# A change to a kernel

A Trainium2 kernel in raw Bass. Each change is traced through the code before it is run; then its result is given, and at the end why.

## The inputs

From the reference program:

~~~python
D_MODEL = 1024
BATCH = 1
SEQ = 256
DEPTH = 1
GRID_W = 64
CTX_LEN = 256
N_MIXERS = 2
A_HEADS = 4
A_DK = 128
A_DV = 256
N_DIR = 2
CHUNK = 64
D_FF = 2816
EPS = 1e-6
A_PROJ = 2 * A_HEADS * A_DK + A_HEADS * A_DV + D_MODEL + 2 * N_DIR * A_HEADS
N_A = sum(1 for i in range(DEPTH) if i % N_MIXERS == 0)
N_B = DEPTH - N_A
DEPTH_2 = 2
N_A_LAYERS = DEPTH_2 // 2
N_B_LAYERS = DEPTH_2 - N_A_LAYERS
N_SUBLAYERS = 3
GLA_HEADS = 4
GLA_DK = D_MODEL // 2 // GLA_HEADS
GLA_DV = D_MODEL // GLA_HEADS
GLA_GATE_RANK = 16
GLA_TAU = 16.0
GLA_CHUNK = 64
MLA_HEADS = 8
QK_NOPE = 128
QK_ROPE = 64
V_HEAD = 128
KV_LORA = 256
Q_LORA = 384
ROPE_THETA = 10000.0
Q_BLOCK = 128
MAX_POS_OFFSET = 1024
_drawn_inputs = setup_inputs
def setup_inputs(seed=0):
    out = dict(first_inputs(seed))
    for name, value in second_inputs(seed + 1).items():
        if name != "x":
            out[name + "_2"] = value
    return out
def setup_inputs(seed=0):
    import zlib
    import numpy as np
    out = dict(_drawn_inputs(seed))
    spreads = {}
    factors = {'g_ffn': 3.145,
     'a_head_gain': 5.197,
     'f_b_conv': 8.0,
     'kv_cond_b_2': 8.0,
     'mla_g_q_2': 3.983}
    for name, (base, spread) in spreads.items():
        noise = np.random.default_rng([zlib.crc32(name.encode()), seed]).standard_normal(out[name].shape)
        drawn = base * np.exp(spread * noise) if base else spread * noise
        out[name] = __import__('jax').numpy.asarray(drawn.astype(out[name].dtype))
    for name, factor in factors.items():
        out[name] = (out[name] * factor).astype(out[name].dtype)
    return out
~~~

## The kernel

This version passes the check below. Parts that the changes do not touch are left out, as marked.

~~~python
import concourse.bass as bass
from concourse import mybir
from contextlib import ExitStack
import numpy as np
D, SEQ, FF = 1024, 256, 2816
P = 128
DT = D // P
FT = FF // P
HEADS, DK, DV, CHUNK = 4, 128, 256, 64
MLA_HEADS, ROPE, Q_LORA = 8, 64, 384
EPS = 1e-6
TILES = 16
CW = TILES * P
# ... lines 14 to 19 left out
N_CHUNKS = C_FFN[-1] + FFN_CHUNKS
EARLY = [C_FFN[1], C_GLA, C_FFN[2], C_FFN[3], C_FFN[4], C_KV + 1]
NORMAL = [c for c in range(N_CHUNKS) if c not in EARLY and c - 1 not in EARLY]
STREAM = list(range(N_CHUNKS))
# ... lines 24 to 28 left out
FIRST_MODS = 16
N_UNITS = N_MOD - FIRST_MODS
COND_UNITS = M_COND[0] - FIRST_MODS
RAW_SLOTS, HI_SLOTS = 5, 4
# ... lines 33 to 56 left out
def build(nc, w_stream, m_stream, w_gup, xT, ctxT, c_cols, c_row, c2_row, cols_d, const_d,
          pos_d, out_d):
    f32, f32r, i32 = mybir.dt.float32, mybir.dt.float32r, mybir.dt.int32
    ALU, ACT, AX = mybir.AluOpType, mybir.ActivationFunctionType, mybir.AxisListType
    LN_EXP = "natural_log_exp_and_others"
    ctx = ExitStack()
    with ctx:
# ... lines 64 to 66 left out
        def sem(name):
            if name not in sems:
                sems[name] = ctx.enter_context(nc.semaphore(name))
            return sems[name]
        raw = sb("raw", [P, RAW_SLOTS, CW])
# ... lines 72 to 75 left out
        X = sb("X", [P, 2, D])
        hh = sb("hh", [P, DT, 2, SEQ], f32r)
        hhi, hlo = hh[:, :, 0], hh[:, :, 1]
# ... lines 79 to 108 left out
        mrow = at("mrow", 4, [4, FIRST_MODS * P])
        hid_hi = at("hid_hi", 8, [P, FT, SEQ], f32r)
        hid_lo = at("hid_lo", 8 + FT, [P, FT, SEQ], f32r)
        XF = at("XF", 36, [P, DT, SEQ])
# ... lines 113 to 155 left out
        SQF = at("SQF", 52, [P, DT, SEQ])
# ... lines 157 to 167 left out
        banks = ctx.enter_context(nc.psum_tensor("bank", [P, 8, 512], f32))
        bank = [banks[:, b] for b in range(8)]
# ... lines 170 to 176 left out
        ident, ones = cst("ident"), cst("ones")
        cb2, crow = cst("sel"), cst("madd")
        s_raw = [sem(f"raw_loaded{j}") for j in range(RAW_SLOTS)]
        s_hi, s_lo, s_pe = sem("chunk_rounded"), sem("chunk_rest"), sem("chunk_used")
# ... lines 181 to 184 left out
        def w_hi(c, a, b):
            if c in EARLY or c - 1 in EARLY:
                return whx[:, int(c not in EARLY), a:b]
            return whi[:, hi_slot(c), a:b]
        def hi_free(c):
            if c in EARLY or c - 1 in EARLY:
                n = EARLY.index(c if c in EARLY else c - 1)
                return ((s_pe, C_FFN[0] + FT + 8), (s_pe, C_FFN[1] + FT + 8), (s_st, 3 * HEADS),
                        (s_pe, C_FFN[2] + FT + 8), (s_pv, MLA_HEADS), (s_pe, C_FFN[3] + FT + 8))[n]
            n = NORMAL.index(c) - HI_SLOTS
            return (s_pe, NORMAL[n] + 1) if n >= 0 else None
        def w_lo(c, a, b):
            return wlo[:, c % RAW_SLOTS, a:b]
        units, units_ahead = [0], {}
        THIRD = COND_UNITS + 2
        def unit_slot(u):
            return u % 2 if u < THIRD else (2, 0, 1)[(u - THIRD) % 3]
        def unit_ahead(u):
            return next((v for v in range(u - 1, -1, -1) if unit_slot(v) == unit_slot(u)),
                        COND_UNITS - 1 if u == THIRD else None)
        def unit_loads(u):
# ... lines 206 to 211 stand in the diff
            act.wait_ge(s_raw[c % RAW_SLOTS], 16 * (c // RAW_SLOTS + 1))
            if hi_free(c):
                act.wait_ge(*hi_free(c))
            nc.scalar.activation(w_hi(c, 0, CW), raw[:, c % RAW_SLOTS], ACT.Copy).then_inc(s_hi, 1)
        def act_half_split(act, c, half):
            if half == 0:
                act.wait_ge(s_raw[c % RAW_SLOTS], 16 * (c // RAW_SLOTS + 1))
                if hi_free(c):
                    act.wait_ge(*hi_free(c))
            a, b = half * D, half * D + D
            ins = nc.scalar.activation(w_hi(c, a, b), raw[:, c % RAW_SLOTS, a:b], ACT.Copy)
            if half:
                ins.then_inc(s_hi, 1)
        def dve_split(dve, c):
            if c >= N_CHUNKS:
                return
            units_ahead[c] = units[0]
            dve.wait_ge(s_hi, c + 1)
            nc.vector.tensor_tensor(w_lo(c, 0, CW), raw[:, c % RAW_SLOTS], w_hi(c, 0, CW).bitcast(f32),
                                    ALU.subtract).then_inc(s_lo, 1)
        def mm(out, lhsT, rhs, start):
            return nc.tensor.matmul(out, lhsT, rhs, start=start, stop=True, skip_group_check=True)
        def mm3(out, c, s, rhi, rlo, start):
            wh, wl = w_hi(c, s * P, (s + 1) * P), w_lo(c, s * P, (s + 1) * P)
            mm(out, wh, rhi, start)
            mm(out, wh, rlo, False)
            return mm(out, wl, rhi, False)
        def mm3w(out, c, w, hi, lo, start):
            wh, wl = w_hi(c, w, w + 512), w_lo(c, w, w + 512)
            mm(out, hi, wh, start)
            mm(out, hi, wl, False)
            return mm(out, lo, wh, False)
        def mm3p(out, c, k, hi, lo, start):
            out = out.rearrange("p (c m n) -> p c m n", c=2, m=2)
            wh, wl = [w.rearrange("p c (m k n) -> p c m k n", m=2, k=DT)[:, :, :, k]
                      for w in (whx if c in EARLY else whi[:, hi_slot(c):hi_slot(c) + 2], wlo[:, c % RAW_SLOTS:c % RAW_SLOTS + 2])]
            mm(out, hi, wh, start)
            mm(out, hi, wl, False)
            return mm(out, lo, wh, False)
        def mm2(out, c, s, both, start):
            mm(out, w_hi(c, s * P, (s + 1) * P), both.rearrange("p a n -> p (a n)"), start)
            return mm(out[:, 0:SEQ], w_lo(c, s * P, (s + 1) * P), both[:, 0], False)
        s_h = sem("input_tile_split")
        s_hhi = sem("input_tile_rounded")
        def pe_pair(pe, c, bk, hi=hhi, lo=hlo, last=True, wait=None, between=None):
            pe.wait_ge(s_lo, c + 1)
            for m in range(2):
                if m and between:
                    between()
                for k in range(DT):
                    if m == 0 and wait is not None:
                        pe.wait_ge(s_h, wait + k + 1)
# ... lines 264 to 278 stand in the diff
                for g in range(4):
                    k = k0 + g
                    ins = mm3w(o, c, g * 512, his[n](k), los[n](k), k == 0)
            ins.then_inc(s_pe, 1)
        s_yb = sem("out_group_ready")
        GROUPS = [(t, h) for t in range(2) for h in range(2)]
        def out_bank(t, h):
            return bank[2 * t + h][:]
# ... lines 287 to 291 left out
        def pe_out_chunk(pe, c, k0, hi, lo, first, fourth=None):
            for g in range(2):
                for t, h in GROUPS:
                    if fourth is not None and (t, h, g) == (1, 1, 0):
                        pe.wait_ge(*fourth)
                    ins = mm3w(out_bank(t, h), c, g * D + h * 512, tok(hi, k0 + g, t), tok(lo, k0 + g, t),
# ... lines 298 to 302 left out
        def pe_out_last(pe, c0, k0, hi, lo, order=TAIL, first=lambda: None, second=lambda: None, mid=None):
            for i, n in order:
                t, h = GROUPS[i]
# ... lines 306 to 318 left out
        def pe_out_long(pe, c0, k0, hi, lo, ready=lambda n: None, pre=lambda half: None):
            for i, n in LONG_TAIL:
                t, h = GROUPS[i]
                if (i, n) == (0, n):
                    pe.wait_ge(s_lo, c0 + n + 1)
# ... lines 324 to 326 left out
                for g in range(2):
                    k = k0 + 2 * n + g
                    ins = mm3w(out_bank(t, h), c0 + n, g * D + h * 512, tok(hi, k, t), tok(lo, k, t), False)
# ... lines 330 to 334 left out
        s_sq, s_stat, s_rstd, s_ln = sem("squares"), sem("mean_square"), sem("rstd"), sem("log_mean_square")
        NORMS = [8, 8] + [2] * 4 + [2] + [3]
        N_X1, N_CTX, N_GHEAD, N_KVL, N_QL = 0, 1, 2, 6, 7
        def sq(n):
            return SQF if n < N_KVL else SQL
        def act_squares(act, n, src, wait=None, table=True):
            if table:
                act.preload_act_table_set(LN_EXP)
            for j in range(NORMS[n]):
                if wait is not None:
                    act.wait_ge(*wait(j))
# ... lines 346 to 351 stand in the diff
                pe.wait_ge(s_ln, n)
            for j in range(NORMS[n]):
                pe.wait_ge(s_sq, before + j + 1)
                ins = mm(bank[7][:, (n % 2) * SEQ:(n % 2 + 1) * SEQ], ones, sq(n)[:, j], j == 0)
            ins.then_inc(s_stat, 1)
        def act_rstd(act, n, dim):
            act.wait_ge(s_stat, n + 1)
            if n:
                act.wait_ge(s_rstd, n)
            nc.scalar.activation(lnt[:], bank[7][:, (n % 2) * SEQ:(n % 2 + 1) * SEQ], ACT.Ln, bias=eps[:, 0:1],
                                 scale=1.0 / dim).then_inc(s_ln, 1)
            act.wait_ge(s_ln, n + 1)
# ... lines 364 to 368 left out
        def link(dve, ins):
            vsteps[0] += 1
            ins.then_inc(s_vstep, 1)
            dve.wait_ge(s_vstep, vsteps[0])
# ... lines 373 to 380 left out
        for _name in ("x1", "ctx", "f0", "f1", "gla", "f2", "f3", "kv", "mla", "f4"):
            MODULATED[_name] = _n
            _n += 8 if _name in ("x1", "ctx") else 4 if _name == "kv" else 11
        def dve_modulate(dve, n, A, sh, stage, src, hi=hhi, lo=hlo):
            u0 = U[stage]
            dve.wait_ge(s_rstd, n + 1)
            for j in range(DT + 1):
                if j < DT:
                    if u0 or j >= 3:
                        dve.wait_ge(s_h, u0 + max(j - 2, 0))
                    nc.vector.scalar_tensor_tensor(out=T[:, j % 3], in0=src[:, j], scalar=A(j), in1=rs(n),
                                                   op0=ALU.mult, op1=ALU.mult).then_inc(s_t, 1)
                if j:
                    k = j - 1
                    dve.wait_ge(s_hhi, u0 + k + 1)
# ... lines 396 to 406 stand in the diff
            _n += 4 if _name == "kv" else 8 if _name in ("x1", "ctx", "lstm_y", "gla_y", "mla_y") else 12
        PIECES = ((0, 2), (2, 4), (4, 6), (6, 8))
        def first_ready(name, k):
            return U[name] + k // 2 + 1
        def second_ready(name, k):
            return U[name] + len(PIECES) + k + 1
# ... lines 413 to 435 left out
        def xrow(t, h):
            return X[:, t, h * 512:(h + 1) * 512]
# ... lines 438 to 444 left out
        def pe_pre(pe, pre, t, halves=(0, 1)):
            for half in halves:
                pe.wait_ge(s_xn, 4 * PRES.index(pre) + 2 * t + half + 1)
                for j in range(4 * half, 4 * half + 4):
# ... lines 449 to 452 left out
                    nc.tensor.transpose(turned(t, j), XN[:, j * P:(j + 1) * P], ident).then_inc(s_tpn, 1)
        def pe_turn_out(pe, t):
            for j in range(DT):
                if j % 4 == 0:
                    pe.wait_ge(s_xu, XU["f4"] + 2 * t + j // 4 + 1)
                nc.tensor.transpose(bank[(6, 4)[t] + j // 4][:, (j % 4) * P:(j % 4 + 1) * P],
                                    X[:, t, j * P:(j + 1) * P], ident).then_inc(s_tpn, 1)
# ... lines 460 to 462 left out
        def dve_half(dve, n):
            dve.wait_ge(s_xsq, OTHERS.index(n) + 1)
            nc.vector.tensor_scalar(uu[:, n:n + 1], ss[:, n, 0:1], 1.0 / D, EPS, ALU.mult, ALU.add).then_inc(s_uu, 1)
# ... lines 466 to 468 left out
        def act_row_rstd(act, n, src, wait, out=False, between=None):
# ... lines 470 to 489 left out
        def act_turned_out(act, t):
            act.wait_ge(s_tpn, turned_from(None) + 8 * t + 8)
            nc.scalar.activation(OUT[:, 4:8, t * P:(t + 1) * P], four(bank[(7, 5)[t]][:]), ACT.Copy).then_inc(s_fo, 1)
# ... lines 493 to 551 left out
        def act_scaled(act, name, t, tiles):
            m0, _, q = PRE[name]
            p0 = turned_from("f3" if name == "kv" else name)
            act.wait_ge(s_h, U[name] + (2 if name == "kv" else len(PIECES)) * t)
# ... lines 556 to 561 left out
        def dve_scaled(dve, name, tiles):
            m0, _, q = PRE[name]
            dve.wait_ge(s_tpn, turned_from(name) + bank_turned(0, tiles[-1]))
# ... lines 565 to 568 left out
        def dve_first_piece(dve, name, i):
# ... lines 570 to 575 left out
            nc.vector.tensor_copy(part(hhi), TX[:, a:b]).then_inc(s_hhi, 1)
            dve.wait_ge(s_hhi, U[name] + i + 1)
            nc.vector.tensor_tensor(part(hlo), TX[:, a:b], part(hhi).bitcast(f32), ALU.subtract).then_inc(s_h, 1)
# ... lines 579 to 588 left out
        def dve_kv_piece(dve, t, b):
            t0, u0 = MODULATED["kv"] + 2 * t, U["kv"] + 2 * t
# ... lines 591 to 593 left out
            dve.wait_ge(s_hhi, u0 + b + 1)
            nc.vector.tensor_tensor(part(klo), TX[:, 4 * b:4 * b + 4], part(khi).bitcast(f32),
                                    ALU.subtract).then_inc(s_h, 1)
        def dve_second_tiles(dve, name):
            t0, u0 = MODULATED[name] + 3, U[name] + len(PIECES)
            for j in range(DT + 1):
                if j < DT:
                    dve.wait_ge(s_t, t0 + j + 1)
                    nc.vector.tensor_copy(tok(hhi, j, 1), TX[:, j]).then_inc(s_hhi, 1)
                if j:
                    k = j - 1
                    dve.wait_ge(s_hhi, u0 + k + 1)
                    nc.vector.tensor_tensor(tok(hlo, k, 1), TX[:, k], tok(hhi, k, 1).bitcast(f32),
                                            ALU.subtract).then_inc(s_h, 1)
# ... lines 608 to 621 left out
        def dve_update(dve, stage, t, behind=lambda h: None):
# ... lines 623 to 625 left out
            for h in range(2):
                dve.wait_ge(s_tw, twc[0] - 1 + h)
                if stage in PLAIN:
                    nc.vector.tensor_tensor(xrow(t, h), xrow(t, h), TW[:, h], ALU.add).then_inc(s_xu, 1)
# ... lines 630 to 633 left out
                else:
                    n = rn("post", stage, t)
                    dve.wait_ge(s_rr, n + 1)
                    nc.vector.scalar_tensor_tensor(out=xrow(t, h), in0=TW[:, h], scalar=rr[:, n:n + 1],
                                                   in1=xrow(t, h), op0=ALU.mult, op1=ALU.add).then_inc(s_xu, 1)
                behind(h)
            if stage == "f0":
# ... lines 641 to 646 left out
                nc.vector.scalar_tensor_tensor(out=uu[:, nf:nf + 1], in0=ss[:, nf, 1:2], scalar=1.0 / D,
                                               in1=uu[:, nf:nf + 1], op0=ALU.mult, op1=ALU.add).then_inc(s_uu, 1)
                dve.wait_ge(s_uu, OTHERS.index(nf) + 1)
                nc.vector.scalar_tensor_tensor(out=uu[:, np_:np_ + 1], in0=uu[:, nf:nf + 1], scalar=EPS,
                                               in1=uu[:, np_:np_ + 1], op0=ALU.mult, op1=ALU.add).then_inc(s_uu, 1)
# ... lines 652 to 695 left out
        def act_gate_row(act, stage, banks):
# ... lines 697 to 700 left out
            for h in range(2):
                nc.scalar.activation(crow[:, h * 512:(h + 1) * 512], bank[banks[h]][:], ACT.Copy).then_inc(s_crow, 1)
# ... lines 703 to 714 left out
        def dve_mod_bias(dve, a, b):
            dve.wait_ge(s_mused, b - FIRST_MODS)
# ... lines 717 to 721 left out
        def dve_gate_coef(dve, stage):
            if stage in PLAIN:
                a = 16 if stage == "lstm" else 40
                dve.wait_ge(s_mused, a + 8 - FIRST_MODS)
                nc.vector.tensor_tensor(mod[:, a:a + 8], mod[:, a:a + 8], cols[:, a:a + 8], ALU.add).then_inc(s_cgo, 1)
# ... lines 727 to 744 left out
        def mcol(a):
            return lambda j: mod[:, a + j:a + j + 1]
# ... lines 747 to 756 left out
        def pe_down_pair(pe, c):
            for t in range(2):
                for d in range(2):
                    if t == 0:
                        pe.wait_ge(s_lo, c + d + 1)
# ... lines 762 to 770 left out
        def pe_ffn(pe, f):
            c0, name = C_FFN[f], f"f{f}"
            pe.wait_ge(s_lo, c0 + 2)
            for t in range(2):
                for k in range(DT):
                    pe.wait_ge(s_h, second_ready(name, k) if t else first_ready(name, k))
# ... lines 777 to 793 left out
            for t in range(2, FT):
                pe.wait_ge(s_lo, c0 + t + 1)
# ... lines 796 to 812 left out
            if f == 3:
                pe.wait_ge(s_h, U["kv"] + 4)
# ... lines 815 to 817 left out
            for d in range(2 if f == 0 else 0, last):
                pe.wait_ge(s_lo, c0 + FT + d + 1)
# ... lines 820 to 827 left out
            if f > 2:
                pe.wait_ge(s_lo, c0 + FT + last + 2)
# ... lines 830 to 843 left out
        def act_ffn(act, f, rows=lambda t: None, after=()):
# ... lines 845 to 847 left out
            nc.scalar.activation(TW[:, 0], bank[4][:], ACT.Copy).then_inc(s_ub, 1)
# ... lines 849 to 853 left out
            nc.scalar.activation(TW[:, 1], bank[5][:], ACT.Copy).then_inc(s_ub, 1)
# ... lines 855 to 862 left out
            def part(t):
# ... lines 864 to 867 left out
                nc.scalar.activation(GU[:, t % 2], banks[:, b:b + 2, SEQ:], ACT.Copy).then_inc(s_part, 1)
            for t in range(FT):
# ... lines 870 to 890 left out
                nc.scalar.activation(hid_hi[:, t], T[:, t % 3], ACT.Copy).then_inc(s_hidhi, 1)
# ... lines 892 to 913 left out
        def dve_ffn(dve, f, after_up=lambda t: None, after=()):
            c0, after = C_FFN[f], dict(after)
            def parts(t):
# ... lines 917 to 920 left out
            def rest(t):
                dve.wait_ge(s_hidhi, FT * f + t + 1)
                nc.vector.tensor_tensor(hid_lo[:, t], T[:, t % 3], hid_hi[:, t].bitcast(f32),
                                        ALU.subtract).then_inc(s_hid, 1)
            for t in range(FT):
# ... lines 926 to 937 left out
                if f == 0:
# ... lines 939 to 942 left out
                    nc.vector.scalar_tensor_tensor(out=CG[:, 64:256], in0=gate[:, 0:192], scalar=w[0], in1=CG[:, 64:256],
                                                   op0=ALU.mult, op1=ALU.add).then_inc(s_cstep, 1)
                    dve.wait_ge(s_cstep, 2 * t + 2)
                    nc.vector.scalar_tensor_tensor(out=CG[:, 0:192], in0=gate[:, 64:256], scalar=w[2], in1=CG[:, 0:192],
                                                   op0=ALU.mult, op1=ALU.add).then_inc(s_conv, 1)
                if t:
                    rest(t - 1)
                if f == 0 and 0 < t < FT - 1:
                    parts(t + 1)
                dve.wait_ge(s_silu, FT * f + t + 1)
                if t == 0:
                    dve.wait_ge(s_h, U["kv"] + 4 if f == 3 else U[f"f{f}"] + 12)
# ... lines 955 to 965 left out
            rest(FT - 1)
            for d in range(FT // 2):
                dve_split(dve, c0 + FT + d + 2)
                mods(dve, DOWN_UNITS[f][d])
                if d in after:
                    after[d]()
        s_in = [sem(f"inputs_loaded{j}") for j in range(8)]
        s_gup, s_c2 = sem("gla_gate_weights_loaded"), sem("second_c_loaded")
# ... lines 974 to 979 stand in the diff
        s_eps = sem("eps_set")
        s_qk, s_vb = sem("qk_bank_read"), sem("v_bank_read")
        s_gr = sem("gates_read")
        s_ga, s_gd = sem("gate_exp_ln"), sem("gate_rows")
        s_uT, s_uc = sem("u_columns"), sem("u_columns_read")
        s_os, s_sg = sem("o_bank_read"), sem("o_sigmoid")
        s_s = sem("qk_scores")
        s_arg, s_e = sem("decay_exponents"), sem("decay_weights")
        s_p, s_num, s_rc = sem("weighted_scores"), sem("head_rows"), sem("denominators_inverted")
        s_y0, s_y1, s_yr = sem("first_direction_scaled"), sem("directions_added"), sem("head_rows_rstd")
        s_yn, s_yt = sem("head_rows_normalised"), sem("head_rows_turned")
        s_y = sem("gated_tile")
        EXPS = 6
        def row_bank(t, d):
# ... lines 994 to 1023 stand in the diff
                if a >= 3:
                    pe.wait_ge(s_qk, a - 2)
                pe_pair(pe, c + 3 + j, 4 + a % 3, *(((hhi, hlo), (chi, clo))[n]), n == 1)
            keys(0, 0)
            pe.wait_ge(s_lo, c + 3)
            pe.wait_ge(s_ln, 2)
            for n, hi, lo in ((1, hhi, hlo), (0, chi, clo)):
                for k in range(DT):
                    if n == 0:
                        pe.wait_ge(s_h, U["ctx"] + k + 1)
                    ins = mm3(bank[7][:, n * SEQ:(n + 1) * SEQ], c + 2, k, hi[:, k], lo[:, k], k == 0)
# ... lines 1035 to 1038 left out
            tiles = [(chi, clo, 0), (chi, clo, 1), (hhi, hlo, 0), (hhi, hlo, 1)]
            his = [lambda k, b=b, t=t: b[:, k, t * P:(t + 1) * P] for b, _, t in tiles]
            los = [lambda k, b=b, t=t: b[:, k, t * P:(t + 1) * P] for _, b, t in tiles]
            def values(j):
                pe_wide(pe, c + 5 + j, 4 * (j % 2), [bank[b + 4 * (j // 2)][:] for b in range(4)], his, los)
            pe.wait_ge(s_xc, 4)
# ... lines 1045 to 1048 left out
            def rows(h):
                if h:
                    pe.wait_ge(s_e, EXPS * h - 1)
                for d in range(2):
                    q = (d * 4 + h) * P
                    ins = mm(bank[2][:, d * SEQ:(d + 1) * SEQ], cst("sel")[0:36, q:q + P], mt[:], True)
# ... lines 1055 to 1085 left out
            def out_chunk(j):
                pe.wait_ge(s_lo, c + 14 + j)
                pe.wait_ge(s_h, U["lstm_y"] + 2 * j + 2)
                if j < 2:
                    pe_out_chunk(pe, c + 13 + j, 2 * j, hhi, hlo, j == 0, None if j else (s_y, 2 * HEADS - 2))
            pe.wait_ge(s_in[5], 16)
# ... lines 1092 to 1129 left out
            out_chunk(1)
            pe.wait_ge(s_y1, 2 * HEADS)
            pe_gate_row(pe, "lstm", (5, 6))
            pe_out_last(pe, c + 15, 4, hhi, hlo, HEAD_TAIL, lambda: out_chunk(2), lambda: out_chunk(3))
        def act_lstm(act):
            c = C_LSTM
            act.wait_ge(s_in[0], 16)
# ... lines 1137 to 1167 stand in the diff
            def values_read(half):
                act.wait_ge(s_pe, c + 7 + 2 * half)
                for b in (1, 3):
                    nc.scalar.activation(V[:, b, 2 * half:2 * half + 2, 0:DV],
                                         bank[b + 4 * half][:].rearrange("p (h v) -> p h v", h=2), ACT.Copy)\
                        .then_inc(s_vb, 1)
            for j in range(9):
# ... lines 1175 to 1195 left out
            def gate_read(j):
                act.wait_ge(s_pe, c + 9 + j + 1)
                nc.scalar.activation(flat(OS[:, 2 * j:2 * j + 2]), bank[3][:], ACT.Copy).then_inc(s_os, 1)
# ... lines 1199 to 1213 left out
            def round_head(h):
                for j in (2 * h, 2 * h + 1):
                    act.wait_ge(s_y, j + 1)
                    nc.scalar.activation(hhi[:, j], T[:, j % 4], ACT.Copy).then_inc(s_hhi, 1)
# ... lines 1218 to 1246 left out
            act.preload_act_table_set(LN_EXP)
# ... lines 1248 to 1264 left out
        def dve_lstm(dve):
            c = C_LSTM
            nc.vector.memset(eps[:], EPS)
            nc.vector.memset(c4[:].bitcast(f32), 0.0).then_inc(s_eps, 1)
            nc.vector.memset(gi[:], 0.0)
            nc.vector.memset(ut[:], 0.0)
            nc.vector.memset(mt[:], 0.0)
            nc.vector.memset(th[:], 0.0)
# ... lines 1273 to 1288 stand in the diff
            nc.vector.tensor_tensor(modc[:], pm[:, 1], cols[:, 0:FIRST_MODS], ALU.add)
# ... lines 1290 to 1295 stand in the diff
            for j in range(2):
                dve.wait_ge(s_pe, c + j + 1)
# ... lines 1298 to 1306 stand in the diff
            link(dve, nc.vector.tensor_scalar(g_all[:], bank[7][:], col("b_gate"), None, ALU.add))
            nc.vector.tensor_copy(gi[0:4], g_all[0:4])
            nc.vector.tensor_copy(two(gi[32:36]), two(g_all[32:36])[:, :, ::-1])
            nc.vector.tensor_copy(gf[0:4], g_all[64:68])
            nc.vector.tensor_copy(two(gf[32:36]), two(g_all[96:100])[:, :, ::-1]).then_inc(s_gr, 1)
            for j in range(2):
# ... lines 1313 to 1321 left out
            link(dve, nc.vector.scalar_tensor_tensor(out=gf[:], in0=gf[:], scalar=0.0, in1=ga[:], op0=ALU.min,
                                                     op1=ALU.subtract))
            link(dve, nc.vector.tensor_tensor_scan(g_all[0:36], ones[0:36, 0:1].to_broadcast([36, 512]), gf[:], 0.0,
                                                   ALU.mult, ALU.add))
            link(dve, nc.vector.tensor_tensor(gi[:], gi[:], g_all[0:36], ALU.subtract))
            link(dve, nc.vector.tensor_tensor_scan(gf[:], gi[:], gi[:], 0.0, ALU.max, ALU.max))
            nc.vector.tensor_tensor(ga[:], gf[:], g_all[0:36], ALU.add).then_inc(s_gr, 1)
# ... lines 1329 to 1340 left out
            def values_read(half):
                if half == 0:
                    nc.vector.memset(V[:, :, :, DV:], 1.0)
                dve.wait_ge(s_pe, c + 7 + 2 * half)
                for b in (0, 2):
                    nc.vector.tensor_copy(V[:, b, 2 * half:2 * half + 2, 0:DV],
                                          bank[b + 4 * half][:].rearrange("p (h v) -> p h v", h=2)).then_inc(s_vb, 1)
# ... lines 1348 to 1383 left out
            def directions(h, t):
                u = 2 * h + t
                dve.wait_ge(s_y0, u + 1)
                nc.vector.scalar_tensor_tensor(out=YA[:, t], in0=row_bank(t, 1)[:, 0:DV], scalar=den[:, u, 1:2],
                                               in1=YA[:, t], op0=ALU.mult, op1=ALU.add).then_inc(s_y1, 1)
# ... lines 1389 to 1394 left out
            def gated(h):
                dve.wait_ge(s_yt, h + 1)
                dve.wait_ge(s_sg, 1)
                if h >= 2:
                    dve.wait_ge(s_h, U["lstm_y"] + 2 * h - 2)
# ... lines 1400 to 1403 left out
            def rest_head(h):
                for v in range(2):
                    j = 2 * h + v
                    dve.wait_ge(s_hhi, U["lstm_y"] + j + 1)
                    nc.vector.tensor_tensor(hlo[:, j], T[:, j % 4], hhi[:, j].bitcast(f32), ALU.subtract)\
                        .then_inc(s_h, 1)
            dve.wait_ge(s_in[5], 16)
# ... lines 1411 to 1515 left out
        def pe_gla(pe):
            c = C_GLA
            pe.wait_ge(s_lo, c + 2)
            for t in range(2):
                for k in range(DT):
                    pe.wait_ge(s_h, second_ready("gla", k) if t else first_ready("gla", k))
# ... lines 1522 to 1528 left out
            pe.wait_ge(s_lo, c + 3)
# ... lines 1530 to 1564 left out
            def updates(h):
# ... lines 1566 to 1568 left out
                for n in range(3):
                    half = slice(64 * (n % 2), 64 * (n % 2) + 64)
# ... lines 1571 to 1590 left out
            def out_chunk(j):
                pe.wait_ge(s_lo, c + 14 + j)
                pe.wait_ge(s_h, U["gla_y"] + 2 * j + 2)
# ... lines 1594 to 1620 left out
            pe_out_long(pe, c + 14, 2, hhi, hlo, lambda n: pe.wait_ge(s_h, U["gla_y"] + 2 * n + 4),
                        lambda half: pe_pre(pe, "f2", 0, (half,)))
        flat = lambda x: x.rearrange("p a b -> p (a b)")
        def act_gla(act):
# ... lines 1625 to 1629 left out
            nc.scalar.activation(GV[:, 0, 0:512], bank[4][:], ACT.Copy).then_inc(s_gvb, 1)
            act_split(act, c + 3)
            act.wait_ge(s_pe, c + 2)
            nc.scalar.activation(GV[:, 1, 0:512], bank[5][:], ACT.Copy).then_inc(s_gvb, 1)
# ... lines 1634 to 1652 left out
            def keys_read(h):
# ... lines 1654 to 1656 left out
                nc.scalar.activation(flat(kut[h % 2][:]), bank[1][:, 0:SEQ], ACT.Copy).then_inc(s_kut, 1)
# ... lines 1658 to 1663 left out
            def round_head(h):
                for j in (2 * h, 2 * h + 1):
                    act.wait_ge(s_y, 2 * HEADS + j + 1)
                    nc.scalar.activation(hhi[:, j], T[:, j % 2], ACT.Copy).then_inc(s_hhi, 1)
# ... lines 1668 to 1691 left out
        def dve_gla(dve):
# ... lines 1693 to 1742 left out
            def states(h):
# ... lines 1744 to 1747 left out
                for n in range(1, 3):
                    dve.wait_ge(s_st, 3 * h + n)
                    nc.vector.scalar_tensor_tensor(out=ST[h % 2][:, n], in0=ST[h % 2][:, n - 1],
                                                   scalar=eb4[:, 4 * h + n, CHUNK - 1:CHUNK],
                                                   in1=upd(n), op0=ALU.mult, op1=ALU.add).then_inc(s_st, 1)
            def finish_head(h):
                dve.wait_ge(s_rstd, N_GHEAD + h + 1)
                dve.wait_ge(s_r, 4)
                dve.wait_ge(s_h, U["gla_y"] + 2 * h)
# ... lines 1757 to 1763 left out
                for v in range(2):
                    j = 2 * h + v
                    dve.wait_ge(s_hhi, U["gla_y"] + j + 1)
                    nc.vector.tensor_tensor(hlo[:, j], T[:, v], hhi[:, j].bitcast(f32), ALU.subtract)\
                        .then_inc(s_h, 1)
# ... lines 1769 to 1804 left out
        def act_latent(act, l0, n, hi=lhi):
            for j in range(n):
                act.wait_ge(s_lt, l0 + j + 1)
                nc.scalar.activation(hi[:, j], T[:, j], ACT.Copy).then_inc(s_lhi, 1)
        def dve_latent(dve, l0, n, norm, g, srcs, hi=lhi, lo=llo):
# ... lines 1810 to 1813 left out
            for j in range(n):
                dve.wait_ge(s_lhi, l0 + j + 1)
                nc.vector.tensor_tensor(lo[:, j], T[:, j], hi[:, j].bitcast(f32), ALU.subtract).then_inc(s_l, 1)
# ... lines 1817 to 1860 left out
        def pe_kv(pe):
# ... lines 1862 to 1865 left out
            pe.wait_ge(s_h, U["mla"] + 12)
            pe_pair(pe, DQ, 2)
            pe.wait_ge(s_lo, KEYS + 1)
# ... lines 1869 to 1874 left out
            pe.wait_ge(s_lo, DQ_UQ + 1)
# ... lines 1876 to 1888 left out
        def act_kv(act):
# ... lines 1890 to 1895 left out
            for b in (1, 3):
                nc.scalar.activation(flat(KN[:, 2 * b:2 * b + 2]), bank[KEY_BANKS[b]][:], ACT.Copy).then_inc(s_kn, 1)
# ... lines 1898 to 1902 left out
            for t, half, b in VALUE_BANKS[1::2]:
                nc.scalar.activation(VM[:, t, half * 512:(half + 1) * 512], bank[b][:], ACT.Copy).then_inc(s_vm, 1)
        def dve_kv(dve):
# ... lines 1906 to 1925 left out
            for t, half, b in VALUE_BANKS[0::2]:
                nc.vector.tensor_copy(VM[:, t, half * 512:(half + 1) * 512], bank[b][:]).then_inc(s_vm, 1)
        def mla_out(h):
            return halves(QUERY_BANKS[h % 4])[h // 4]
        def pe_mla(pe):
# ... lines 1931 to 1934 left out
            for j, s0, count in ((DQ_UQ, 8, 2), (UQ1, 0, 5), (UQ2, 0, 5)):
                pe.wait_ge(s_lo, j + 1)
# ... lines 1937 to 1966 left out
            def values(h):
                pe.wait_ge(s_ptr, h + 1)
                pe.wait_ge(s_qn, h % 4 + 1)
                if h >= 4:
                    pe.wait_ge(s_h, U["mla_y"] + h - 3)
# ... lines 1972 to 1974 left out
                mm(o[:, P:], v(1), PT[:, h % 2, 2 * P:], False).then_inc(s_pv, 1)
# ... lines 1976 to 1988 left out
            pe.wait_ge(s_lo, c + 1)
            for g in range(2):
                for t, half in GROUPS[2:] + GROUPS[:2]:
                    if g == 0 and (t, half) != (1, 1):
                        pe.wait_ge(s_h, U["mla_y"] + (7 + half if t == 0 else 6))
# ... lines 1994 to 1996 left out
        def act_mla(act):
            c = C_MLA_OUT
            act_split(act, UQ2)
            for b in range(4):
# ... lines 2001 to 2003 left out
                nc.scalar.activation(flat(QN[:, 2 * b:2 * b + 2]), bank[QUERY_BANKS[b]][:], ACT.Copy).then_inc(s_qn, 1)
            def round_head(h):
                act.wait_ge(s_pv, h + 1)
                nc.scalar.activation(hhi[:, h], mla_out(h), ACT.Copy).then_inc(s_hhi, 1)
# ... lines 2008 to 2015 left out
            for h in range(MLA_HEADS):
# ... lines 2017 to 2021 left out
                nc.scalar.activation(PT[:, h % 2], bank[6][:, 0:3 * P], ACT.Copy).then_inc(s_ptr, 1)
# ... lines 2023 to 2031 left out
        def dve_mla(dve):
# ... lines 2033 to 2038 left out
            def softmax(h):
# ... lines 2040 to 2043 left out
                nc.vector.scalar_tensor_tensor(out=s, in0=bank[(5, 4)[h % 2]][:, 0:3 * P], scalar=(P + ROPE) ** -0.5,
                                               in1=cst("amask"), op0=ALU.mult, op1=ALU.add).then_inc(s_scr, 1)
# ... lines 2046 to 2051 left out
            def rest_head(h):
                dve.wait_ge(s_hhi, U["mla_y"] + h + 1)
                nc.vector.tensor_tensor(hlo[:, h], mla_out(h), hhi[:, h].bitcast(f32), ALU.subtract).then_inc(s_h, 1)
# ... lines 2055 to 2120 left out
        def _(sp):
            sp.dma_start(ccol[:], c_cols).then_inc(s_in[0], 16)
            unit = [0]
            def rows(n):
                for u in range(unit[0], min(n, N_UNITS)):
                    if unit_ahead(u) is not None:
                        sp.wait_ge(s_mused, unit_ahead(u) + 1)
                    sp.dma_start(unit_row(u), m_stream[u]).then_inc(s_mod[unit_slot(u)], 16)
                    unit[0] = u + 1
            def chunks(a, b):
# ... lines 2131 to 2137 stand in the diff
                    rows(ahead + (3 if ahead >= COND_UNITS else 2))
# ... lines 2139 to 2147 stand in the diff
            chunks(12, N_CHUNKS)
            rows(N_UNITS)
            for t in range(2):
                for b in range(2):
                    sp.wait_ge(s_fo, 2 * t + 2)
                    sp.dma_start(out_d[:, 4 * b:4 * b + 4, t * P:(t + 1) * P],
                                 OUT[:, 4 * b:4 * b + 4, t * P:(t + 1) * P]).then_inc(s_out, 16)
            sp.wait_ge(s_out, 64)
        @block.gpsimd
        def _(pool):
            pool.wait_ge(s_lo, C_LSTM + 1)
            pool.dma_start(cb[:], c_row.partition_broadcast(P)).then_inc(s_in[4], 16)
# ... lines 2160 to 2167 left out
def _by_output(w):
    return _tiles(w).reshape(P, -1, CW).transpose(1, 0, 2)
def _by_input(w):
    return _tiles(w).transpose(0, 2, 1, 3).reshape(P, -1, CW).transpose(1, 0, 2)
def _wide(w):
    k, m = w.shape
    return w.reshape(k // P, P, m // 512, 512).transpose(1, 2, 0, 3).reshape(P, -1, CW).transpose(1, 0, 2)
# ... lines 2175 to 2209 left out
def kernel(**inputs):
# ... lines 2211 to 2246 left out
    w_stream = np.ascontiguousarray(np.concatenate(stream, axis=0))
# ... lines 2248 to 2276 left out
~~~

## The check

Each version is built for the chip and then run in the instruction-level simulator with its race detector on. The run must end, and the outputs must be finite and agree with the reference within bounds. A version can fail by a data race, a semaphore race, a deadlock, NaN or inf, wrong values, a read of memory that it has not written, or a refusal by the build. The simulator fills memory that was never written with NaN and refuses most reads of bytes that still belong to an earlier tile.

## Change 1, to the kernel above

~~~diff
--- before.py
+++ after.py
@@ -206,6 +206,27 @@
             return sum(unit_slot(v) == unit_slot(u) for v in range(u + 1))
         def unit_row(u):
             return cb[:] if unit_slot(u) == 2 else mring[:, unit_slot(u)]
+        HALF = CW // 2
+        s_rawh = {c: sem(f"raw_half_loaded{c}") for c in (0, DT - 1)}
+        s_hih, s_loh = sem("chunk_half_rounded"), sem("chunk_half_rest")
+        def act_first_half(act, c):
+            if c in s_rawh:
+                act.wait_ge(s_rawh[c], 16)
+            else:
+                act.wait_ge(s_raw[c % RAW_SLOTS], 16 * (c // RAW_SLOTS + 1))
+            if hi_free(c):
+                act.wait_ge(*hi_free(c))
+            nc.scalar.activation(w_hi(c, 0, HALF), raw[:, c % RAW_SLOTS, 0:HALF], ACT.Copy).then_inc(s_hih, 1)
+        def act_second_half(act, c):
+            act.wait_ge(s_raw[c % RAW_SLOTS], 16 * (c // RAW_SLOTS + 1))
+            nc.scalar.activation(w_hi(c, HALF, CW), raw[:, c % RAW_SLOTS, HALF:], ACT.Copy).then_inc(s_hi, 1)
+        def dve_halves(dve, c):
+            units_ahead[c] = units[0]
+            for half, (rounded, rest) in enumerate(((s_hih, s_loh), (s_hi, s_lo))):
+                a = half * HALF
+                dve.wait_ge(rounded, c + 1)
+                nc.vector.tensor_tensor(w_lo(c, a, a + HALF), raw[:, c % RAW_SLOTS, a:a + HALF],
+                                        w_hi(c, a, a + HALF).bitcast(f32), ALU.subtract).then_inc(rest, 1)
         def act_split(act, c):
             if c >= N_CHUNKS:
                 return
@@ -264,15 +285,28 @@
                     ins = mm3(bank[bk][:, m * SEQ:(m + 1) * SEQ], c, m * DT + k, hi[:, k], lo[:, k], k == 0)
             if last:
                 ins.then_inc(s_pe, 1)
-        def pe_first_chunks(pe, u0, parts):
-            for k in range(DT):
-                pe.wait_ge(s_h, u0 + k + 1)
-                for c, b, tiles in parts:
-                    for m in range(tiles):
-                        ins = mm3(b[:, m * SEQ:(m + 1) * SEQ], c, m * DT + k, hhi[:, k], hlo[:, k],
-                                  k == 0 and m == 0)
-                    if k == DT - 1:
-                        ins.then_inc(s_pe, 1)
+        def pe_first_chunks(pe, u0, c):
+            def high(k, n):
+                for m in range(2):
+                    w = w_hi(c + n, (m * DT + k) * P, (m * DT + k + 1) * P)
+                    mm(bank[4 + n][:, m * SEQ:(m + 1) * SEQ], w, hhi[:, k], k == 0 and m == 0)
+                    mm(bank[4 + n][:, m * SEQ:(m + 1) * SEQ], w, hlo[:, k], False)
+            pe.wait_ge(s_hi, c + 1)
+            for k in range(DT + 2):
+                if k < DT:
+                    pe.wait_ge(s_h, u0 + k + 1)
+                    high(k, 0)
+                if k == 2:
+                    pe.wait_ge(s_hi, c + 2)
+                if k >= 2:
+                    high(k - 2, 1)
+            for n in range(2):
+                pe.wait_ge(s_lo, c + n + 1)
+                for k in range(DT):
+                    for m in range(2):
+                        ins = mm(bank[4 + n][:, m * SEQ:(m + 1) * SEQ],
+                                 w_lo(c + n, (m * DT + k) * P, (m * DT + k + 1) * P), hhi[:, k], False)
+                ins.then_inc(s_pe, 1)
         def pe_wide(pe, c, k0, outs, his, los):
             pe.wait_ge(s_lo, c + 1)
             for n, o in enumerate(outs):
@@ -346,6 +380,22 @@
                 if n and j == 0:
                     act.wait_ge(s_stat, n)
                 nc.scalar.activation(sq(n)[:, j], src(j), ACT.Square).then_inc(s_sq, 1)
+        s_pair = sem("squares_paired")
+        def act_first_squares(act):
+            act.wait_ge(s_in[3], 16)
+            for j in range(0, DT, 4):
+                nc.scalar.activation(SQF[:, j:j + 4], XF[:, j:j + 4], ACT.Square).then_inc(s_sq, 4)
+        def dve_first_pairs(dve):
+            for j in (0, 4):
+                dve.wait_ge(s_sq, j + 4)
+                ins = nc.vector.tensor_tensor(SQF[:, j:j + 2], SQF[:, j:j + 2], SQF[:, j + 2:j + 4], ALU.add)
+            link(dve, ins)
+            nc.vector.tensor_tensor(SQF[:, 0:2], SQF[:, 0:2], SQF[:, 4:6], ALU.add).then_inc(s_pair, 1)
+        def pe_first_stat(pe):
+            pe.wait_ge(s_pair, 1)
+            for j in range(2):
+                ins = mm(bank[7][:, 0:SEQ], ones, SQF[:, j], j == 0)
+            ins.then_inc(s_stat, 1)
         def pe_stat(pe, n):
             before = sum(NORMS[:n])
             if n:
@@ -396,11 +446,12 @@
                     nc.vector.scalar_tensor_tensor(out=lo[:, k], in0=T[:, k % 3], scalar=sh(k),
                                                    in1=hi[:, k].bitcast(f32), op0=ALU.add,
                                                    op1=ALU.subtract).then_inc(s_h, 1)
-        def act_modulate(act, sh, stage, hi=hhi):
+        def act_modulate(act, sh, stage, hi=hhi, between=lambda j: None):
             t0 = MODULATED[stage]
             for j in range(DT):
                 act.wait_ge(s_t, t0 + j + 1)
                 nc.scalar.activation(hi[:, j], T[:, j % 3], ACT.Identity, bias=sh(j)).then_inc(s_hhi, 1)
+                between(j)
         U, _n = {}, 0
         for _name in ("x1", "ctx", "lstm_y", "f0", "f1", "gla", "gla_y", "f2", "f3", "kv", "mla", "mla_y", "f4"):
             U[_name] = _n
@@ -974,6 +1025,7 @@
         s_out = sem("output_stored")
         s_bc = sem("decay_rows_broadcast")
         s_scol, s_c4h, s_c4 = sem("c_silu"), sem("c_rounded"), sem("c_split")
+        s_mg, s_mrow2 = sem("first_mods_group"), sem("last_mods_rows")
         s_mrow, s_mT, s_mm0 = sem("first_mods_rows"), sem("first_mods_columns"), sem("first_mods_read")
         s_xt, s_xc = sem("x_tokens_transposed"), sem("x_tokens_copied")
         s_cb = sem("c_rows_silu")
@@ -994,30 +1046,42 @@
             return bank[4 + 2 * t + d]
         def turned_bank(h):
             return bank[3 if h < HEADS - 1 else 4]
+        X_BANKS = (4, 5, 6, 0)
         def pe_lstm(pe):
             c = C_LSTM
+            def turn_x(n):
+                t, h = GROUPS[n]
+                for j in range(4):
+                    ins = nc.tensor.transpose(bank[X_BANKS[n]][:, j * P:(j + 1) * P],
+                                              XF[:, 4 * h + j, t * P:(t + 1) * P], ident)
+                ins.then_inc(s_xt, 1)
             pe.wait_ge(s_c4, 1)
             for k in range(DT):
                 if k == 4:
                     pe.wait_ge(s_in[6], 16)
-                    pe_stat(pe, N_X1)
-                pe.wait_ge(s_lo, k + 1)
+                    pe.wait_ge(s_in[3], 16)
+                    for n in range(3):
+                        turn_x(n)
+                    pe_first_stat(pe)
                 for g in range(4):
+                    if g % 2 == 0:
+                        pe.wait_ge((s_loh, s_lo)[g // 2], k + 1)
                     mm(bank[g][:], c4[:, k], w_hi(k, g * 512, (g + 1) * 512), k == 0)
                     ins = mm(bank[g][:], c4[:, k], w_lo(k, g * 512, (g + 1) * 512), False)
+                    if k == DT - 1 and g < 3:
+                        ins.then_inc(s_mg, 1)
                 ins.then_inc(s_pe, 1)
-            pe.wait_ge(s_mrow, 4)
-            for m in range(FIRST_MODS):
-                ins = nc.tensor.transpose(bank[4][:, 4 * m:4 * m + 4], mrow[:, m * P:(m + 1) * P], ident[0:4, 0:4])
+            pe.wait_ge(s_ln, 1)
+            for g in range(4):
+                pe.wait_ge((s_mrow, s_mrow2)[g // 2], g % 2 + 1)
+                for m in range(4 * g, 4 * g + 4):
+                    ins = nc.tensor.transpose(bank[7][:, SEQ + 4 * m:SEQ + 4 * m + 4], mrow[:, m * P:(m + 1) * P],
+                                              ident[0:4, 0:4])
             ins.then_inc(s_mT, 1)
-            for t in range(2):
-                for j in range(DT):
-                    ins = nc.tensor.transpose(out_bank(t, j // 4)[:, (j % 4) * P:(j % 4 + 1) * P],
-                                              XF[:, j, t * P:(t + 1) * P], ident)
-            ins.then_inc(s_xt, 1)
+            turn_x(3)
+            pe.wait_ge(s_xc, 3)
+            pe_first_chunks(pe, U["x1"], c)
             pe.wait_ge(s_mm0, 1)
-            pe.wait_ge(s_lo, c + 2)
-            pe_first_chunks(pe, U["x1"], [(c, bank[4], 2), (c + 1, bank[5], 2)])
             pe_stat(pe, N_CTX)
             def keys(j, n):
                 a = 2 + 2 * j + n
@@ -1137,31 +1201,37 @@
             nc.scalar.activation(scol[:], ccol[:], ACT.Silu).then_inc(s_scol, 1)
             act.wait_ge(s_scol, 1)
             act.wait_ge(s_eps, 1)
+            act.preload_act_table_set(LN_EXP)
             for n in range(2):
                 nc.scalar.activation(c4[:, :, 2 * n:2 * n + 1], scol[:, :, n:n + 1], ACT.Copy).then_inc(s_c4h, 1)
+            def halves_of(j):
+                act_first_half(act, j)
+                act_second_half(act, j)
+            def x_tokens(n):
+                act.wait_ge(s_xt, n + 1)
+                t, h = GROUPS[n]
+                nc.scalar.activation(xrow(t, h), bank[X_BANKS[n]][:], ACT.Copy).then_inc(s_xc, 1)
             for j in range(4):
-                act_split(act, j)
-            act_squares(act, N_X1, lambda j: XF[:, j], lambda j: (s_in[3], 16), False)
-            act_split(act, 4)
-            act_split(act, 5)
-            act_split(act, 6)
-            act_split(act, 7)
-            act_split(act, c)
-            act_split(act, c + 1)
-            act.wait_ge(s_pe, 8)
-            for g in range(2):
-                nc.scalar.activation(mrow[:, g * 512:(g + 1) * 512], bank[g][0:4], ACT.Copy).then_inc(s_mrow, 1)
-            act.preload_act_table_set(LN_EXP)
+                halves_of(j)
+            act_first_squares(act)
+            x_tokens(0)
+            halves_of(4)
+            x_tokens(1)
+            for j in range(5, 8):
+                halves_of(j)
             act_rstd(act, N_X1, D)
-            act_modulate(act, mcol(0), "x1")
+            act_first_half(act, c)
+            for g in (2, 3):
+                act.wait_ge(*((s_mg, 3) if g == 2 else (s_pe, DT)))
+                nc.scalar.activation(mrow[:, g * 512:(g + 1) * 512], bank[g][0:4], ACT.Copy).then_inc(s_mrow2, 1)
+            act_second_half(act, c)
+            act_modulate(act, mcol(0), "x1", between=lambda j: act_split(act, c + 1) if j == 0 else None)
             act_split(act, c + 2)
             act_squares(act, N_CTX, lambda j: XC[:, j], lambda j: (s_in[2], 16), False)
             act_split(act, c + 3)
             act_rstd(act, N_CTX, D)
             act_modulate(act, lambda j: modc[:, j:j + 1], "ctx", chi)
-            act.wait_ge(s_xt, 1)
-            for t in range(2):
-                nc.scalar.activation(xrow(t, 1), out_bank(t, 1), ACT.Copy).then_inc(s_xc, 1)
+            x_tokens(3)
             act.wait_ge(s_in[4], 16)
             nc.scalar.activation(cb[:], cb[:], ACT.Silu).then_inc(s_cb, 1)
             act.preload_act_table_set(LN_EXP)
@@ -1273,16 +1343,19 @@
             dve.wait_ge(s_c4h, 2)
             nc.vector.tensor_tensor(c4[:, :, 1:4:2], scol[:], c4[:, :, 0:4:2].bitcast(f32), ALU.subtract)\
                 .then_inc(s_c4, 1)
-            for j in range(c + 1):
-                dve_split(dve, j)
-            dve.wait_ge(s_pe, 8)
-            for g in range(2, 4):
+            for j in range(DT):
+                dve_halves(dve, j)
+                if j == 3:
+                    dve_first_pairs(dve)
+                    dve.wait_ge(s_xt, 3)
+                    nc.vector.tensor_copy(xrow(1, 0), bank[X_BANKS[2]][:]).then_inc(s_xc, 1)
+            for g in range(2):
+                dve.wait_ge(s_mg, g + 1)
                 nc.vector.tensor_copy(mrow[:, g * 512:(g + 1) * 512], bank[g][0:4]).then_inc(s_mrow, 1)
-            dve_split(dve, c + 1)
             dve.wait_ge(s_in[1], 16)
             dve.wait_ge(s_mT, 1)
             nc.vector.tensor_reduce(CG[:, 0:2 * FIRST_MODS],
-                                    bank[4][:, 0:4 * FIRST_MODS].rearrange("p (m t) -> p m t", t=2), AX.X, ALU.add)\
+                                    bank[7][:, SEQ:SEQ + 4 * FIRST_MODS].rearrange("p (m t) -> p m t", t=2), AX.X, ALU.add)\
                 .then_inc(s_mm0, 1)
             dve.wait_ge(s_mm0, 1)
             pm = CG[:, 0:2 * FIRST_MODS].rearrange("p (m t) -> p t m", t=2)
@@ -1290,6 +1363,8 @@
             link(dve, nc.vector.tensor_tensor(mod[:, 0:FIRST_MODS], pm[:, 0], cols[:, 0:FIRST_MODS], ALU.add))
             dve_coef_pre(dve, 1, 8, col("g_mix", 0, 8))
             dve_modulate(dve, N_X1, cq(1), mcol(0), "x1", XF)
+            dve_split(dve, c)
+            dve_split(dve, c + 1)
             dve_coef_pre(dve, 0, 8, col("g_mix", 0, 8), modc)
             dve_split(dve, c + 2)
             dve_split(dve, c + 3)
@@ -1298,9 +1373,6 @@
                 nc.vector.tensor_copy(flat(Q[:, 2 * j:2 * j + 2]), bank[4 + j][:]).then_inc(s_qk, 1)
             dve_modulate(dve, N_CTX, cq(0), lambda j: modc[:, j:j + 1], "ctx", XC, chi, clo)
             nc.vector.memset(gf[:], 0.0)
-            dve.wait_ge(s_xt, 1)
-            for t in range(2):
-                nc.vector.tensor_copy(xrow(t, 0), out_bank(t, 0)).then_inc(s_xc, 1)
             two = lambda x: x.rearrange("p (a b) -> p a b", a=2)
             dve_split(dve, c + 4)
             dve.wait_ge(s_pe, c + 3)
@@ -2131,7 +2203,12 @@
                 for c in range(a, b):
                     if c >= RAW_SLOTS:
                         sp.wait_ge(s_pe, c - RAW_SLOTS + 1)
-                    sp.dma_start(raw[:, c % RAW_SLOTS], w_stream[STREAM[c]]).then_inc(s_raw[c % RAW_SLOTS], 16)
+                    a = 0
+                    if c in s_rawh:
+                        a = HALF
+                        sp.dma_start(raw[:, c % RAW_SLOTS, 0:a], w_stream[STREAM[c], :, 0:a]).then_inc(s_rawh[c], 16)
+                    sp.dma_start(raw[:, c % RAW_SLOTS, a:], w_stream[STREAM[c], :, a:])\
+                        .then_inc(s_raw[c % RAW_SLOTS], 16)
                     if c in EARLY and c not in (C_GLA, C_FFN[2], C_KV + 1):
                         continue
                     ahead = units_ahead[c - 2] if c > DT + 3 else -2
@@ -2139,9 +2216,9 @@
             chunks(0, 4)
             sp.dma_start(XF[:], xT).then_inc(s_in[3], 16)
             sp.dma_start(con[:, 0:2 * P], const_d[:, 0:2 * P]).then_inc(s_in[6], 16)
-            chunks(4, 6)
+            chunks(4, 8)
             sp.dma_start(cols[:], cols_d).then_inc(s_in[1], 16)
-            chunks(6, 10)
+            chunks(8, 10)
             sp.dma_start(XC[:], ctxT).then_inc(s_in[2], 16)
             chunks(10, 12)
             sp.dma_start(con[:, 2 * P:], const_d[:, 2 * P:]).then_inc(s_in[5], 16)
~~~

### Trace

1. Hunks in order.
   - Half helpers: `HALF`=1024, semaphores `s_rawh[0]`, `s_rawh[7]`, `s_hih`, `s_loh`.
   - `pe_first_chunks`: banks 4 and 5, with the high products ahead of the low ones.
   - Squares: SQF written by two wide ACT ops (`s_sq` +4 each), summed on DVE (`s_pair`), two stat matmuls into bank 7.
   - `act_modulate`: a `between` callback. New `s_mg`, `s_mrow2`.
   - `pe_lstm`: x transposes into `X_BANKS` (4,5,6,0), mod transposes into bank 7 columns 256 to 319.
   - `act_lstm` and `dve_lstm`: reordered splits, mrow and X copies.
   - DMA: chunks 0 and 7 loaded as halves, `cols` moved behind chunk 7.

2. Loads. In `chunks`, `a = 0` shadows the parameter, but `range(a, b)` is already evaluated. For chunk 0, columns 0:1024 add 16 to `s_rawh[0]` and the rest adds 16 to `s_raw[0]`. For chunk 7 the rest is the second load on `s_raw[2]`, giving 32. `act_second_half` waits 16*(7//5+1)=32, so every later `s_raw` value is unchanged. The slot 2 load of chunk 7 follows `s_pe`>=3, after chunk 2 was used. Each `s_rawh` semaphore has one DMA, so two loads cannot mix.

3. Split counts. ACT runs first halves 0..7 (`s_hih` 1..8) and second halves (`s_hi` 1..8). Chunk 8 then gives `s_hih` 9 and `s_hi` 9, and `act_split(c + 1)` gives 10. DVE waits `s_hih`>=j+1, then `s_hi`>=j+1, raising `s_loh` and `s_lo`. `dve_split(dve, c)` waits `s_hi`>=9. Is the first half of chunk 8 covered? ACT is strict FIFO and the second half carries the count, so it is. PE waits `s_loh` at g=0 and `s_lo` at g=2; columns g*512 fall in the matching halves.

4. Slot reuse. First half 4 waits `hi_free(4)`=(s_pe,1), taking the early chunks as NORMAL; chunk 7 waits 4, chunk 8 waits 5, chunk 9 waits 6. `wlo` slot 0 is rewritten for chunk 5 after its raw load, which followed `s_pe`>=1. PE read both halves of chunk 0 before that count.

5. Squares. Is `SQF[:, 0:2]` of the first add complete before the third add? `link` waits on the second add; the first is one instruction earlier on the strict FIFO queue. The sums are 0+2, 1+3, then 4+6, 5+7, then together: all eight tiles land in two columns. The first add waits `s_sq`>=4 and touches tiles 0..3 while ACT writes 4..7, disjoint. `s_sq` ends at 8, and `pe_stat(N_CTX)` waits 9 to 16, consistent. SQF is rewritten for ctx only behind `act.wait_ge(s_stat, n)` with n=1, raised after both stat matmuls.

6. Is an increment of 4 on ACT allowed? The Trainium skill's overview states that compute semaphores increment by 1, and the printed code otherwise uses 1 there. Nothing printed shows a refusal of `then_inc(s_sq, 4)`. The arithmetic is sound; a small risk of a build refusal stays.

7. Cycle hunt at k=4. PE has `s_pe`=4, needs `s_in[6]` and `s_in[3]` (loads issued after chunks 0..3 with no PE wait), transposes n=0..2, then waits `s_pair`. ACT runs `act_first_squares` before `x_tokens(0)`, so `s_pair` does not depend on a stalled ACT. DVE pairs first, then waits `s_xt`>=3, which PE reached before the stat. ACT goes on to `halves_of(4)`, `x_tokens(1)`, and chunks 5..7, whose raw loads need `s_pe` 1, 2, 3. No cycle.

8. Banks 4, 5, 6. Each is read after its own `s_xt` value while PE moves to the next bank. PE overwrites 4 and 5 after `pe.wait_ge(s_xc, 3)`. Could the fourth increment stand in for one of the three? `x_tokens(3)` follows `act_modulate` x1, which needs `s_t` from DVE, which comes after the DVE copy of bank 6 in program order. The three are therefore the first three. `keys(0, 0)` on bank 6 (a=2) is covered too.

9. Banks 0..3. At k=7, `s_mg` counts g=0, 1, 2 and `s_pe`=8 covers g=3. DVE reads banks 0, 1 at 1, 2; ACT reads bank 2 at 3 and bank 3 at 8. PE transposes group g after `s_mrow` 1, 2 and `s_mrow2` 1, 2, whose column spans g*512 match m=4g..4g+3. Then `turn_x(3)` overwrites bank 0, already read. Its reader `x_tokens(3)` finishes before `pe.wait_ge(s_xc, 4)`, ahead of `values` writing bank 0. The GROUPS mapping gives xrow (0,0), (0,1), (1,0), (1,1), each once.

10. Bank 7. The stat is at 0:256, read by Ln. PE waits `s_ln`>=1 before touching 256:320, so ACT and PE do not meet. DVE reduces 64 columns into 32 after `s_mT`, and PE rewrites 256:512 for ctx only after `s_mm0`. The bit clears hit finished values only.

11. `pe_first_chunks`. k=0: `s_hi`>=9, `s_h`>=u0+1, start on m=0; m=1 finds its bits cleared by that start and overwrites. k=2: `s_hi`>=10, then high(0,1) starts bank 5. k=8 and 9 run high(6,1) and high(7,1). The low loops wait `s_lo` 9 and 10, add w_lo·hhi for all 16 tiles and raise `s_pe` to 9, 10. The same three products remain. DVE copies Q from bank 4 after `s_pe` 9, when PE touches only bank 5.

12. Does moving `dve_split(c)` behind modulate stall PE? The high products need only `s_hi`. ACT reaches `act_split(c+1)` after j=0; it needs raw 9 (`s_pe`>=5) and `s_pe`>=6, both met by the mods loop. DVE modulate then gets its `s_hhi`, and splits 8 and 9 follow. The pool queue waits `s_lo`>=9 for `cb`, which still arrives. Chunks 10 and 11 need `s_pe` 6 to 8. It ends.

13. Tables and removed waits. LN_EXP is preloaded after Silu and before Ln; `eps` is guarded by `s_eps`. The removed ACT `s_pe` 8 is replaced by `s_mg` 3 and `s_pe` 8. `cols` still has `dve.wait_ge(s_in[1], 16)`. The overlays in the left-out `at` lines cannot be traced.

14. Weighing. The riskiest new access is the bank 0 reuse by `turn_x(3)`, closed by the `s_mrow` waits before it and `pe.wait_ge(s_xc, 4)` after it. No fault is found; the increment of 4 and unseen overlays leave the doubt. The forecast is that the check will pass.

Verdict before the run: it passes the check (chance of passing: 86 in 100).

### Result

The version passed the check. It also gave the right result on a Trainium2 chip.

## Why change 1 passed

A near version failed with a data race:

~~~text
PsumBankConflict: PSUM bank conflict (core 0): PE WRITE(bank) and the earlier Activation READ(bank) both use PSUM bank 7, partitions 0-31, and nothing orders them: the earlier instruction is Activation instruction #24 and engine PE is only synchronized with Activation instructions through #23.
Prior Instruction I-8165 : ACT Activation wait:S[mean_square]>=1 out=[dt.float32@lnt_set:[[256, 128], [1, 256]]] in=[dt.float32@bank_set+3584:[[4096, 128], [1, 256]], dt.float32@eps_set:[[1, 128], [1, 1]], 0.0009765625, 0] func=ActivationFunctionType.Ln  update:S[log_mean_square]++1
[cut]
~~~

From that version to this one:

~~~diff
--- before.py
+++ after.py
@@ -1072,4 +1072,5 @@
                         ins.then_inc(s_mg, 1)
                 ins.then_inc(s_pe, 1)
+            pe.wait_ge(s_ln, 1)
             for g in range(4):
                 pe.wait_ge((s_mrow, s_mrow2)[g // 2], g % 2 + 1)
~~~

The place most easily broken is PSUM bank 7. ACT's `Ln` reads `bank[7][:, 0:256]` while PE next transposes the modulation rows into columns 256 to 319 of the same bank. The line that keeps them apart is `pe.wait_ge(s_ln, 1)`, since the `Ln` itself raises `s_ln` on completion.

The near version lacked only that line, and its message names bank 7, a PE write and ACT instruction #24, the `Ln` on `bank_set+3584`. The printed ACT order, counted from the Silu as 1, makes #23 the second half of chunk 7 (3 + 8 + 2 + 1 + 2 + 1 + 6 = 23). PE had ordered itself behind that through `s_lo`. For g = 0 and 1 PE waits on `s_mrow`, which DVE raises after its bank 0 and 1 copies, so nothing there follows the `Ln`. The `s_mrow2` waits, raised by ACT after the `Ln`, come only at g = 2.

The rule comes from the PSUM page and the message alike: two engines may not be in one bank and quadrant at once, even at disjoint columns. The page gives this as a real hardware error on trn2.

Bank 7 is left safely afterwards too: `pe.wait_ge(s_mm0, 1)` precedes the ctx statistics.

The trace in hindsight. The forecast was right, and step 10 decided it: it named the `Ln`, columns 256:320 and the `s_ln` wait. Step 14 ranked the bank 0 reuse as riskiest; the near run shows bank 7 breaking, a case step 10 had closed.

Step 11 has a false detail: "when PE touches only bank 5". DVE splits two chunks before copying Q, so PE may already be in bank 7 (`pe_stat`) or bank 6 (`keys(0, 0)`). Bank 4 is protected by `pe.wait_ge(s_qk, a - 2)` at a = 3.

The result settles step 6's doubt: an increment of 4 on ACT builds, and the chip gave the right result. Step 13's unseen `at` overlays were not traced; the simulator reported no fault there. Chunk numbers rest on `C_LSTM` = 8, inferred because its definition is left out.

To carry over. When a change places new PE output in unused columns of a PSUM bank that another engine reads, check for a wait on that reader's completion before the first write, not merely before a later one.
